# A change to a kernel

A Trainium2 kernel in Tile. Each change is traced through the code before it is run; then its result is given, and at the end why.

## The inputs

From the reference program:

~~~python
D_MODEL = 1024
BATCH = 1
SEQ = 1024
DEPTH = 1
DEC_BATCH = 8
DEC_SEQ = 8
PAST_LEN = 8192
PAGE_SIZE = 128
GROUP_W = D_MODEL // 4
MIX_W = 4 * GROUP_W
RET_HEADS = 4
RET_DK = GROUP_W // RET_HEADS
RET_DV = GROUP_W // RET_HEADS
RET_CHUNK = 64
ROPE_BASE = 10000.0
HG_HEADS = 4
HG_DK = GROUP_W // HG_HEADS
HG_DV = GROUP_W // HG_HEADS
HG_CHUNK = 16
HG_MIN_FORGET = 1e-30
SSD_HEADS = 4
SSD_HEADDIM = GROUP_W // SSD_HEADS
SSD_GROUPS = 2
SSD_STATE = 128
SSD_CONV = 4
SSD_CHUNK = 128
SSD_CONV_DIM = GROUP_W + 2 * SSD_GROUPS * SSD_STATE
S5_CH = 16
S5_GROUPS = GROUP_W // S5_CH
S5_STATE = 64
D_FF = 4 * D_MODEL
IN_COLS = 8 * GROUP_W + GROUP_W + SSD_CONV_DIM + SSD_HEADS + GROUP_W
EPS = 1e-6
kernel_name = 'hybrid_retention_hgrn2_ssd_s5_step'
_first_inputs = setup_inputs
_narrow_inputs = setup_inputs
~~~

The reference program's inputs, by name, type and shape:

~~~text
x_prompt: float32 [1, 1024, 1024]
x_sample: float32 [8, 8, 1024]
state_ret: float32 [1, 8, 4, 64, 64]
state_hgrn: float32 [1, 8, 4, 64, 64]
state_ssd: float32 [1, 8, 4, 128, 64]
state_ssd_conv: float32 [1, 8, 3, 768]
state_s5_re: float32 [1, 8, 16, 64]
state_s5_im: float32 [1, 8, 16, 64]
norm_mix: float32 [1, 1024]
w_in: float32 [1, 1024, 3332]
w_out: float32 [1, 1024, 1024]
hg_lb_logits: float32 [1, 256]
ssd_conv_w: float32 [1, 4, 768]
ssd_conv_b: float32 [1, 768]
ssd_dt_bias: float32 [1, 4]
ssd_a_log: float32 [1, 4]
ssd_d: float32 [1, 4]
ssd_norm: float32 [1, 256]
s5_a_re: float32 [1, 16, 64]
s5_a_im: float32 [1, 16, 64]
s5_log_dt: float32 [1, 16]
s5_b_re: float32 [1, 16, 64, 16]
s5_b_im: float32 [1, 16, 64, 16]
s5_c_re: float32 [1, 16, 16, 64]
s5_c_im: float32 [1, 16, 16, 64]
s5_d: float32 [1, 256]
s5_glu_w: float32 [1, 256, 256]
s5_glu_b: float32 [1, 256]
norm_mlp: float32 [1, 1024]
w_up: float32 [1, 1024, 4096]
w_down: float32 [1, 4096, 1024]
norm_final: float32 [1024]
~~~

## The kernel

This version passes the check below. Parts that the changes do not touch are left out, as marked.

~~~python
import math
from contextlib import ExitStack
import numpy as np
import concourse.bass as bass
import concourse.tile as tile
from concourse import mybir
from concourse._compat import with_exitstack
F32 = mybir.dt.float32
F32R = mybir.dt.float32r
I32 = mybir.dt.int32
U8 = mybir.dt.uint8
AF = mybir.ActivationFunctionType
OP = mybir.AluOpType
AX = mybir.AxisListType
PSUM = bass.MemoryType.PSUM
DRAM = bass.MemoryType.DRAM
NT = 1088
NP = 1024
TILES = [(t * 128, 128) for t in range(8)] + [(1024, 64)]
# ... lines 20 to 26 stand in the diff
IN_COLS = 3332
LOG_GAMMA = [math.log(1.0 - 2.0 ** (-5.0 - h)) for h in range(4)]
SEQ = ('qqqiiiiiii', 'BBBBiiBvvvBBvBvvBvvvBkkkkAAkkskkkxCxsBxxxsxxxxAsAAxxAssxxxxsAxxsAxxAAA', 'ooCoooooCooCCoCCooooooCooCoooCoooCooooooopppppppppCppppppppppppppppppppppppp')
ORDER = ([8, 0, 1, 2, 3, 4, 5, 6, 7], [0, 1, 2, 3, 4, 5, 6, 7, 8])
RW = 'tile'
PE_, PX_, PW_ = 2000, 0, 2000
BA, BT, BP = 2, 2, 2
NW, NSO, NSG = 9, 6, 2
RINGS = {'it': 4, 'scT': 2, 'qk': 2, 'ps': 2, 'qpk': 2, 'kh': 2, 'kst': 2, 'p0': 1, 'qh': 2, 'os': 2, 'sq': 1, 'mixt': 1,
         'ox': 1, 'S': 2, 'xbc': 2, 'qz': 2, 'z': 2, 'e': 2, 'smk': 1, 'v1': 1, 'v2': 1, 'xd': 1, 'btk': 1, 'y': 2,
         'csq': 1, 'cmix': 1, 'cox': 1, 'ST': 2}
NPL = 2
# ... lines 39 to 41 left out
def constants():
    c = {}
    p = np.arange(128)
    ident = np.eye(128, dtype=np.float32)
# ... lines 46 to 55 left out
    for t, (t0, n) in enumerate(TILES):
# ... lines 57 to 70 left out
    for pr in range(2):
        for par in range(2):
            g8[64 * par:64 * par + 64, pr] = math.exp(8 * LOG_GAMMA[2 * pr + par])
            g8[64 * par:64 * par + 64, 2 + pr] = math.exp(1024 * LOG_GAMMA[2 * pr + par])
    lev = np.zeros((128, 6, 64), np.float32)
    for i, hh in enumerate((32, 16, 8, 4, 2, 1)):
# ... lines 77 to 87 left out
    c['ident'] = ident
# ... lines 89 to 91 left out
def tile_hybrid_trunk(ctx: ExitStack, tc: tile.TileContext, I, O, C):
    nc = tc.nc
    V, S, G, T = nc.vector, nc.scalar, nc.gpsimd, nc.tensor
    def pool(name, bufs=1, **k):
        return ctx.enter_context(tc.tile_pool(name=name, bufs=bufs, **k))
    pers = pool('pers')
    sm_p = pool('sm', 2)
# ... lines 99 to 101 left out
    ps = psx.enter_context(tc.tile_pool(name='ps', bufs=2, space=PSUM))
    inp = ctx.enter_context(ExitStack())
    wp = inp.enter_context(tc.tile_pool(name='wp', bufs=1))
    st = inp.enter_context(tc.tile_pool(name='st', bufs=2))
    def early(n):
        return tc.high_priority(offset=n) if n >= 0 else tc.high_priority()
    def act(out, in_, func=AF.Copy, **k):
        S.activation(out, in_, func, **k)
    def tt(out, a, b, op, eng=None):
        (eng or V).tensor_tensor(out, a, b, op=op)
    def mul(out, a, b, eng=None):
        tt(out, a, b, OP.mult, eng)
    def add(out, a, b, eng=None):
        tt(out, a, b, OP.add, eng)
    def sub(out, a, b, eng=None):
        tt(out, a, b, OP.subtract, eng)
    def stt(out, a, s, b, op0, op1):
        V.scalar_tensor_tensor(out, a, s, b, op0=op0, op1=op1)
    def ts(out, a, s1, s2=None, op0=OP.mult, op1=None, eng=None):
        if op1 is None:
            (eng or V).tensor_scalar(out, a, s1, None, op0=op0)
        else:
            (eng or V).tensor_scalar(out, a, s1, s2, op0=op0, op1=op1)
    def bc(ap, shape):
        return ap.to_broadcast(shape)
    def rsqrt(out, src, scale, eps, shape):
        p, n = shape
        a = sm_p.tile([128, 16], F32, tag='rsa', name='rsa')[:p, :n]
        y = sm_p.tile([128, 16], F32, tag='rsy', name='rsy')[:p, :n]
        w = sm_p.tile([128, 16], F32, tag='rsw', name='rsw')[:p, :n]
        ts(a, src, scale, eps, OP.mult, OP.add)
        ts(y.bitcast(I32), a.bitcast(I32), -0.5, float(0x5f1ffff9), OP.mult, OP.add)
        mul(w, y, y)
        stt(w, a, -0.703952253 * 0.375, w, OP.mult, OP.mult)
        stt(y, w, 0.703952253 * 0.375 * 2.38924456, y, OP.add, OP.mult)
        mul(w, y, y)
        stt(w, w, 1.0 / 0.140625, a, OP.mult, OP.mult)
        stt(w, w, -10.0 / 3.0, w, OP.add, OP.mult)
        stt(out, w, 5.0, y, OP.add, OP.mult)
# ... lines 141 to 148 left out
    ident = pers.tile([128, 128], F32, name='ident')
    nc.sync.dma_start(ident, C['ident'])
    gate = sm_p.tile([128, 1], F32, name='gate', bufs=1)
# ... lines 152 to 157 left out
    for m in (128, 64, 8, 4, 2, 64, 1, 16):
        cut.append(small[:, o:o + m])
# ... lines 160 to 165 left out
    R1 = pers.tile([128, NT], F32, name='R1')
    gmlp = pers.tile([128, 8], F32, name='gmlp')
    one = pers.tile([128, 1], F32, name='one')
    HH = pers.tile([128, 8, NT], F32R, tag='HH', name='HH', bufs=1)
# ... lines 170 to 182 left out
    def load_x(t):
        t0, n = TILES[t]
        xt = XT[t]
        for hf in range(2):
            pt = ps.tile([128, 4, 128], F32, tag=('tr', 'pm')[hf], name='pt', bufs=2)
            for j in range(4):
                T.transpose(pt[:, j, :n], xt[:n, hf * 512 + j * 128:hf * 512 + (j + 1) * 128], ident[:n, :n])
            hi = HH[:, 4 * hf:4 * hf + 4, t0:t0 + n]
            act(hi, pt[:, :, :n])
            sub(HL[:, 4 * hf:4 * hf + 4, t0:t0 + n], pt[:, :, :n], hi.bitcast(F32))
        s2 = sm_p.tile([128, 2], F32, tag='s2', name='s2')
        junk = sg_('xj', (128, 2, 512), mybir.dt.bfloat16)
        for hf in range(2):
            act(junk[:n, hf], xt[:n, hf * 512:hf * 512 + 512], AF.Square, accum_out=s2[:n, hf:hf + 1])
        add(ss[:n, t:t + 1], s2[:n, 0:1], s2[:n, 1:2])
        rsqrt(rstd[:n, t:t + 1], ss[:n, t:t + 1], 1.0 / 1024, EPS, (n, 1))
        ts(nrstd[:n, t:t + 1], rstd[:n, t:t + 1], -1.0)
    def row_rstd():
        for a in range(0, 9, 4):
            pt = ps.tile([128, 4, 128], F32, tag='tr', name='pt', bufs=BT)
            m = min(4, 9 - a)
            for t in range(a, a + m):
                n = TILES[t][1]
                T.transpose(pt[:, t - a, :n], bc(rstd[:n, t:t + 1], [n, 128]), ident[:n, :n])
            w = sum(TILES[t][1] for t in range(a, a + m))
            act(R1[:, a * 128:a * 128 + w], pt.rearrange('p a b -> p (a b)')[:, :w])
    w_in = I['w_in'].rearrange('o k c -> (o k) c')
    def load_w(*cols):
        n = sum(m for _, m in cols)
        per = 2 if n <= 260 else 1
        out = []
        for k in range(0, 8, per):
# ... lines 215 to 222 left out
            with early(PW_):
                for j in range(per):
# ... lines 225 to 227 left out
                    out.append((hi[:, c], lo[:, c]))
# ... lines 229 to 231 left out
        acc = ps.tile([128, 512], F32, tag='acc', name='acc', bufs=BA)
# ... lines 233 to 240 left out
        acc = ps.tile([128, 512], F32, tag='acc', name='acc', bufs=BA)
# ... lines 242 to 249 left out
    def to_mix(g, t, y, tag):
        t0, n = TILES[t]
        pt = ps.tile([128, 4, 128], F32, tag='tr', name='pt', bufs=BT)
        for j in range(2):
            T.transpose(pt[:, j, :n], y[:n, j * 128:(j + 1) * 128], ident[:n, :n])
# ... lines 255 to 259 left out
    def per_head(ap, n):
        return bc(ap[:, :, None], [n, 4, 64])
# ... lines 262 to 267 left out
        acc = proj_tok(w, t, 512)
# ... lines 269 to 276 left out
        acc = proj_tok(w, t, 260)
# ... lines 278 to 283 left out
    def in_qk(w, t):
# ... lines 285 to 287 left out
        acc = proj_tok(w, t, 512)
        with early(PE_):
# ... lines 290 to 295 left out
            stt(qv[:n], av[:n], rs, bc(tab[:n, 0, :, None], [n, 256, 2]), OP.mult, OP.mult)
            add(qk[:n], qk[:n], tmp[:n].rearrange('p f e -> p (f e)'), eng=G)
            nc.sync.dma_start(scratch('qk', t, (128, 512))[:n], qk[:n])
    def in_qf(w, ci):
        a, n = CHUNKS[ci]
        d = scratch('qfk', ci, (128, 6, 384))
        for m in range(4):
            acc = proj_feat(w, m * 128, ci)
            with early(PE_):
                sg, o = sg_('xr'), so('qf')
                mul(o[:, :n], acc[:, :n], R1[:, a:a + n])
# ... lines 307 to 310 left out
                else:
# ... lines 312 to 314 left out
                    act(o[:, :n], o[:, :n], AF.Identity, scale=oml[:, b:b + 1], bias=low[:, b:b + 1])
# ... lines 316 to 338 left out
                pu = ps.tile([128, 4, 128], F32, tag='tr', name='pt', bufs=BT).rearrange('p a b -> p (a b)')
# ... lines 340 to 357 left out
        for _ in range(2):
# ... lines 359 to 363 left out
        pt = ps.tile([128, 4, 128], F32, tag='tr', name='pt', bufs=BT)
# ... lines 365 to 369 left out
    def group_A():
# ... lines 371 to 373 left out
        def tile_(t):
# ... lines 375 to 379 left out
            pt = ps.tile([128, 4, 128], F32, tag='tr', name='pt', bufs=BT)
# ... lines 381 to 400 left out
            else:
                def fin(h, r, sn, s0, pu):
# ... lines 403 to 410 left out
            for p in range(2):
                if 0 < t < 8:
                    T.matmul(po[:n, p * 128:p * 128 + 128], qT[:, p, :n], SBD[t % 2][:, p, :], start=False, stop=False,
                             skip_group_check=True)
# ... lines 415 to 439 left out
            sq = ring('sq', (128, 256))
# ... lines 441 to 451 left out
    def group_B():
# ... lines 453 to 462 left out
        def tile_(t):
# ... lines 464 to 486 left out
            f0, f1 = halves(f, 1)
            for hh in levels:
# ... lines 489 to 492 left out
                if hh == 1:
                    kh = key
                    mul(qhv, qzr, bc(f1[:, None], [128, 2, 2, nb, hh]))
                    pl, pr = halves(pre, 1)
# ... lines 497 to 501 left out
                else:
                    pl, pr = halves(pre, hh)
# ... lines 504 to 532 left out
            pt = ps.tile([128, 4, 128], F32, tag='tr', name='pt', bufs=BT)
# ... lines 534 to 547 left out
            else:
                def fin(h, r, sn, s0, pu):
# ... lines 550 to 577 left out
            sq = ring('sq', (128, 256))
# ... lines 579 to 589 left out
    def in_xbc():
# ... lines 591 to 600 left out
            pt = ps.tile([128, 4, 128], F32, tag='tr', name='pt', bufs=BT)
# ... lines 602 to 604 left out
        last = st.tile([128, 6, 27], F32, name='c_last', bufs=1)
# ... lines 606 to 642 left out
            pt = ps.tile([128, 4, 128], F32, tag='tr', name='pt', bufs=BT)
# ... lines 644 to 649 left out
    def group_C():
# ... lines 651 to 683 left out
        pb = ps.tile([128, 4, 128], F32, tag='tr', name='pt', bufs=BT).rearrange('p a b -> p (a b)')
# ... lines 685 to 700 left out
        pt = ps.tile([128, 4, 128], F32, tag='tr', name='pt', bufs=BT)
# ... lines 702 to 708 left out
        def tile_(t):
# ... lines 710 to 717 left out
            sc = ps.tile([128, 512], F32, tag='tr', name='c_sc', bufs=2)[:, None]
# ... lines 719 to 729 left out
            pt = ps.tile([128, 4, 128], F32, tag='tr', name='pt', bufs=BT)
# ... lines 731 to 744 left out
            if t == 8:
                def cs(shape):
                    return work['stage'].tile(list(shape), F32, tag='cs', name='cs', bufs=4)
                px = ps.tile([128, 512], F32, tag='tr', name='px', bufs=2)[:, None]
# ... lines 749 to 762 left out
                        pu = ps.tile([128, 4, 128], F32, tag='tr', name='pt', bufs=BT).rearrange('p a b -> p (a b)')
# ... lines 764 to 772 left out
                for p in range(2):
                    T.matmul(po[:64, 256 + p * 128:384 + p * 128], ox[:, p], ident, start=False, stop=False,
                             skip_group_check=True)
# ... lines 776 to 801 left out
            sq = ringc('csq', (128, 256))
# ... lines 803 to 814 left out
    low = pers.tile([128, 2], F32, name='b_low')
    oml = pers.tile([128, 2], F32, name='b_oml')
    def group_D(wu):
# ... lines 818 to 834 left out
        pt = ps.tile([128, 4, 128], F32, tag='tr', name='pt', bufs=BT)
# ... lines 836 to 939 left out
        qr, qi = nt(), nt()
# ... lines 941 to 962 left out
        mul(BB1, b1, gb(qr), eng=G)
        mul(bw, b2, gb(qi), eng=G)
        add(BB1, BB1, bw, eng=G)
        mul(BB2, b2, gb(qr), eng=G)
        mul(bw, b1, gb(qi), eng=G)
        sub(BB2, BB2, bw, eng=G)
# ... lines 969 to 974 left out
            pt = ps.tile([128, 4, 128], F32, tag='tr', name='pt', bufs=BT)
# ... lines 976 to 986 left out
        for i in range(2):
# ... lines 988 to 991 left out
            pt = ps.tile([128, 4, 128], F32, tag='tr', name='pt', bufs=BT)
            T.transpose(pt[:, 0, :], sn, ident)
            x = d2('d_s0', (128, 8, 16))
            act(x.rearrange('p b g -> p (b g)'), pt[:, 0, :])
            s0.append(x)
        ts(s0[1], s0[1], sgn)
        u_d = dram.tile([16, 16, 8, 136], F32, name='u_d')
        for m in range(2):
            uf = work['p'].tile([128, 8, 136], F32, tag='u8', name='d_u', bufs=2)
            for ci, (a, n) in enumerate(CHUNKS):
                acc = proj_feat(wu, m * 128, ci)
                mul(uf[:, :, a // 8:(a + n) // 8].rearrange('p t n -> p n t'),
                    acc[:, :n].rearrange('p (n t) -> p n t', t=8), R1[:, a:a + n].rearrange('p (n t) -> p n t', t=8))
# ... lines 1005 to 1007 left out
        mul(dsk, dsk, bc(dm[:, None, :], [128, 16, 16]), eng=G)
        UT = []
        for q in range(4):
# ... lines 1011 to 1013 left out
            UT.append(uT)
# ... lines 1015 to 1020 left out
        V.tensor_copy(T16c[:, :, 0], E[0][0])
        V.tensor_copy(T16s[:, :, 0], E[0][1])
        V.memset(T8c[:, :, 0], 1.0)
        V.memset(T8s[:, :, 0], 0.0)
        def double(c, s, w, m, e):
            ecb, esb = (bc(x[:, :, None], [128, 16, m]) for x in e)
# ... lines 1027 to 1029 left out
            sub(c[:, :, hi], c[:, :, hi], w[:, :, lo])
# ... lines 1031 to 1038 left out
        V.memset(pwr[:, 0, 7], 1.0)
        V.memset(pwr[:, 1, 7], 0.0)
        for t in range(7):
            act(pwr[:, :, t], pw[:, :, 6 - t])
        def outer(out, a, b, eng=None):
            mul(out, bc(a[:, :, None, :], [128, 4, 8, 16]), bc(b.rearrange('p t g -> p g t')[:, :, :, None], [128, 4, 8, 16]),
                eng=eng)
        def gelu(src, n, dst):
            y2, sg = d2('d_y2', (128, 512)), d2('d_sg', (128, 512))
            act(y2[:n], src[:n], AF.Square)
# ... lines 1049 to 1054 left out
        for q in range(4):
# ... lines 1056 to 1060 left out
            pf = ps.tile([128, 4, 128], F32, tag='tr', name='pt', bufs=BT)
            pk = ps.tile([128, 512], F32, tag='pm', name='d_pk', bufs=BP)
            for g in range(4):
                fg = ft[:, g].rearrange('p t c -> p (t c)')
                T.transpose(pf[:, g, :], fg, ident)
                T.matmul(pk[:, g * 16:g * 16 + 16], fg, C1[:, 4 * q + g], start=g == 0, stop=True, skip_group_check=True)
# ... lines 1067 to 1085 left out
            sub(c1v, c1v, twv)
# ... lines 1087 to 1089 left out
            for g in range(4):
                T.matmul(pw_[:, 0, g * 128:g * 128 + 128], fb[:, g, :128], UT[q][:, g, :128], start=g == 0, stop=True,
                         skip_group_check=True)
                T.matmul(pw_[:, 1, g * 128:g * 128 + 128], fb[:, g, 64:192], UT[q][:, g, :128], start=g == 0, stop=True,
                         skip_group_check=True)
# ... lines 1095 to 1100 left out
            for g in range(4):
                V.tensor_tensor_scan(zz[:, g, 1:129], bc(r8[:, 4 * q + g:4 * q + g + 1], [128, 128]), wt[:, g], 0.0,
# ... lines 1103 to 1114 left out
            for g in range(4):
# ... lines 1116 to 1118 left out
                T.matmul(py[:, c], UT[q][:, g, :128], MM[:, :, g, :], start=g == 0, stop=False, skip_group_check=True)
                T.matmul(py[:, c], cs[:, g, :128], ga, start=False, stop=False, skip_group_check=True)
                T.matmul(py[:, c], sn[:, g, :128], gb_, start=False, stop=True, skip_group_check=True)
                T.matmul(pys[:8, c], UT[q][:, g, 128:], MM[:, :, g, :], start=g == 0, stop=False, skip_group_check=True)
                T.matmul(pys[:8, c], s0[0][:, :, gg], ga, start=False, stop=True, skip_group_check=True)
            pws = ps.tile([128, 4, 128], F32, tag='tr', name='pt', bufs=BT)
            for g in range(4):
                T.matmul(pws[:, 0, g * 8:g * 8 + 8], fb[:, g, :128], UT[q][:, g, 128:], start=g == 0, stop=True,
                         skip_group_check=True)
# ... lines 1128 to 1135 left out
        pt = ps.tile([128, 4, 128], F32, tag='tr', name='pt', bufs=BT)
        T.transpose(pt[:16, 0, :], zl[:, 0], ident)
        T.transpose(pt[:16, 1, :], zl[:, 1], ident)
# ... lines 1139 to 1146 left out
        mul(sx, s0[0], bc(pw[:, 0, 7:8], [128, 8, 16]))
        add(sx, sx, sv)
        mul(s0[1], s0[1], bc(pw[:, 1, 7:8], [128, 8, 16]))
        add(sx, sx, s0[1])
        pt = ps.tile([128, 4, 128], F32, tag='tr', name='pt', bufs=BT)
        T.transpose(pt[:, 0, :], sx.rearrange('p b g -> p (b g)'), ident)
# ... lines 1153 to 1156 left out
        gw_ = [d2('d_glu', (128, 256)) for _ in range(2)]
# ... lines 1158 to 1165 left out
        for t in range(0, 8, 2):
            pt = ps.tile([128, 4, 128], F32, tag='tr', name='pt', bufs=BT)
            for i in range(2):
                for k in range(2):
                    T.transpose(pt[:, 2 * k + i, :], ygv[:, t + i, k * 128:k * 128 + 128], ident)
# ... lines 1171 to 1173 left out
        pt = ps.tile([128, 4, 128], F32, tag='tr', name='pt', bufs=BT)
        for t in range(8):
            for k in range(2):
                T.transpose(pt[:, k, t * 8:t * 8 + 8], ygsv[:, t, k * 128:k * 128 + 128], ident[:8, :8])
# ... lines 1178 to 1195 left out
    def spill_x():
        for k in range(8):
# ... lines 1198 to 1201 left out
            yield
    def each(f, n, *cols):
        w = load_w(*cols)
        for i in (range(n) if n < 9 else ORDER[0]):
            f(w, i)
            yield
    gens = {'s': spill_x(), 'A': group_A(), 'B': group_B(), 'C': group_C(), 'x': in_xbc(),
# ... lines 1209 to 1212 left out
    def run(seq):
        for k in seq:
            next(gens[k], None)
# ... lines 1216 to 1241 left out
    def load_mix(k, p, hi, lo):
        mf = p.tile([128, NT], F32, tag='mf', name='mf', bufs=2)
        nc.sync.dma_start(mf, mix_d[k])
        for a, n in CHUNKS:
            act(hi[:, a:a + n], mf[:, a:a + n])
            sub(lo[:, a:a + n], mf[:, a:a + n], hi[:, a:a + n].bitcast(F32))
    def load_out(d, ks, p, bufs=2):
# ... lines 1249 to 1261 left out
        sub(wlo, raw, whi.bitcast(F32))
        return whi, wlo
    def out_mm(acc, w, parts):
        for i, (hi, lo) in enumerate(parts):
            T.matmul(acc, w[0][:, i], hi, start=i == 0, stop=False)
            T.matmul(acc, w[0][:, i], lo, start=False, stop=False)
            T.matmul(acc, w[1][:, i], hi, start=False, stop=i == len(parts) - 1)
    LATE, EARLY = (4, 5), (6, 7, 2, 3, 0, 1)
    HF = pers.tile([128, 8, NT], F32, tag='HH', name='HF', bufs=1)
# ... lines 1271 to 1273 left out
    def out_early():
        with tc.tile_pool(name='o1', bufs=2, reuse_waits=RW) as o1:
            ML = o1.tile([128, 6, NT], F32R, name='ML', bufs=1)
            for i, k in enumerate(EARLY):
                load_mix(k, o1, HL[:, i], ML[:, i])
                yield
            for d in range(8):
                w = load_out(d, EARLY, o1)
                xk = o1.tile([128, NT], F32, tag='mf', name='xk', bufs=2)
                nc.sync.dma_start(xk, x_d[d])
                for a, n in CHUNKS:
                    acc = ps.tile([128, 512], F32, tag='acc', name='acc', bufs=BA)[:, :n]
                    out_mm(acc, w, [(HL[:, i, a:a + n], ML[:, i, a:a + n]) for i in range(6)])
                    add(HF[:, d, a:a + n], xk[:, a:a + n], acc)
                    yield
# ... lines 1289 to 1302 stand in the diff
            add(x1, x1, acc)
# ... lines 1304 to 1364 stand in the diff
    run(SEQ[2][:cut])
    xh = ctx.enter_context(tc.tile_pool(name='xh', bufs=1))
    XH = xh.tile([128, 2, 8, HALF], F32R, name='XH')
    XHF = XH.rearrange('p h k n -> p (h k n)')
    XLF = HL.rearrange('p k n -> p (k n)')
    XL = XLF.rearrange('p (h k n) -> p h k n', h=2, k=8)
    up = ctx.enter_context(ExitStack())
    up0 = up.enter_context(tc.tile_pool(name='up0', bufs=1, reuse_waits=RW))
    def pair():
        return up0.tile([128, 2, 288], F32, tag='cp', name='cp', bufs=5)
    def cp():
        return pair().rearrange('p a n -> p (a n)')[:, :HALF]
    def split(w, src, eng=None):
        act(w[:, 0], src)
        sub(w[:, 1], src, w[:, 0].bitcast(F32), eng=eng)
        return w
    def raw_up(j):
        out = []
        for h in range(2):
            raw = up0.tile([128, 4, 256], F32, tag='uraw', name='uraw', bufs=2)
            nc.scalar.dma_start(raw, w_up[h * 512:h * 512 + 512, j * 256:j * 256 + 256].rearrange('(a p) c -> p a c', p=128))
            out.append(raw)
# ... lines 1387 to 1397 left out
    pair()
    WP = [plain_up(0)]
# ... lines 1400 to 1402 left out
    upr = up.enter_context(tc.tile_pool(name='upr', bufs=1, reuse_waits=RW))
    WP += [plain_up(j) for j in range(1, NPL)]
    ps2 = pool('ps2', 4, space=PSUM, reuse_waits=RW)
    banks = [0]
    def bank(tag=None):
        banks[0] ^= 1
        return ps2.tile([128, 1024], F32, tag='acc%d' % (banks[0] if tag is None else tag), name='acc', bufs=2)
    def both(acc):
        return acc[:, 512 - PARTS[0][1]:512 + PARTS[1][1]]
# ... lines 1412 to 1414 left out
    def mms(acc, W, X, first):
        for i, (w, x) in enumerate(zip(W, X)):
            T.matmul(acc, w[0], x[0], start=first and i == 0, stop=False, skip_group_check=True)
            T.matmul(acc, w[0], x[1], start=False, stop=False, skip_group_check=True)
            T.matmul(acc, w[1], x[0], start=False, stop=i == len(W) - 1, skip_group_check=True)
    def wparts(W):
        return [(W[:, 0, k], W[:, 1, k]) for k in range(W.shape[2])]
    def htile():
        return upr.tile([128, 2, 576], F32, tag='h', name='h', bufs=4)
    def wforms(a11, a12, a21, a22, tmp, form, eng):
        s1, s2 = tmp()
        s3, s4 = tmp()
        yield form(a11, 0)
        yield form(a12, 1)
        add(s1, a21, a22, eng=eng[0])
        sub(s2, s1, a11, eng=eng[1])
        yield form(s2, 2)
        yield form(s1, 3)
        sub(s3, a11, a21, eng=eng[2])
        yield form(s3, 4)
        sub(s4, a12, s2, eng=eng[3])
        yield form(s4, 6)
        yield form(a22, 5)
    T3 = ctx.enter_context(tc.tile_pool(name='t3', bufs=1, side='right', reuse_waits=RW)).tile([128, 2, 4, HALF], F32R, name='T3')
    sums = {}
    def raw_x(c, kk):
        o, n = PARTS[c]
        xq = upr.tile([128, 5, 288], F32, tag='xq', name='xq', bufs=2)
        for h in range(2):
            nc.sync.dma_start(xq[:, 1 + 2 * h:3 + 2 * h, :n],
                              x1_d[kk + 4 * h].rearrange('p (s n) -> p s n', s=2)[:, :, o:o + n])
# ... lines 1446 to 1449 left out
    def sums_x(c):
        o, n = PARTS[c]
        for kk in range(4):
            xq = first_x.pop() if first_x else raw_x(c, kk)
            t3, b11, b12, b21, b22 = (xq[:, i, :n] for i in range(5))
            g0, g1 = (gmlp[:, k:k + 1] for k in (kk, kk + 4))
            act(b12, b12, scale=g0)
            act(b22, b22, scale=g1)
            sub(t3, b22, b12, eng=G if c else V)
            stt(b12, b11, ng[:, kk:kk + 1], b12, OP.mult, OP.add)
            sub(b22, b22, b12)
            stt(b21, b21, g1, b22, OP.mult, OP.subtract)
            if not sums:
                sums[0] = pers.tile([128, 2, 4, 2, HALF], F32R, tag='HH', name='T12', bufs=1)
            for w, t in ((sums[0][:, :, kk, :, o:o + n], xq[:, 2:5:2, :n]), (T3[:, :, kk, o:o + n], t3)):
                act(w[:, 0], t)
                sub(w[:, 1], t, w[:, 0].bitcast(F32))
# ... lines 1467 to 1510 stand in the diff
        if f == 4:
            return [tuple(T3[:, i, kk, o:o + n] for i in range(2)) for kk in range(4)]
        half, k0 = {0: (0, 0), 1: (0, 4), 5: (1, 0), 6: (1, 4)}[f]
        return [(XH[:, half, k, o:o + n], XL[:, half, k, o:o + n]) for k in range(k0, k0 + 4)]
    def stmp():
        s = upr.tile([128, 5, 288], F32, tag='xq', name='S', bufs=2).rearrange('p a b -> p (a b)')
        return [s[:, i * 512:i * 512 + 512].rearrange('p (a b) -> p a b', a=4) for i in range(2)]
    def up_raw(j):
        ra, rb = raw_up(j)
        return ra[:, :, :128], rb[:, :, :128], ra[:, :, 128:], rb[:, :, 128:]
    for j in range(NPL, 16):
        store = (nc.sync if j < 15 else nc.scalar).dma_start
        W = dict(zip(ORD, wforms(*up_raw(j), stmp, lambda src, f: wform(src), (G, G, V, G))))
        B, U = {}, {}
        hp = [upr.tile([128, 2, 576], F32, tag='h', name='h', bufs=4)[:, :, :HALF] for _ in range(4)]
        H = {1: hp[0][:, 0], 5: hp[0][:, 1], 4: hp[3][:, 0], 6: hp[3][:, 1]}
        for f in ORD:
            if FIRST[f]:
                B[BANK[f]] = bank()
            for o, n in PARTS:
                mms(both(B[BANK[f]])[:, o:o + n], wparts(W[f]), xform(f, o, n), FIRST[f])
            acc = both(B[BANK[f]])
            if f in (0, 2, 3):
                u = cp()
                act(u, acc)
                U[{0: 1, 2: 6, 3: 4}[f]] = u
                continue
            h = H[f]
            if f == 5:
# ... lines 1540 to 1548 stand in the diff
            stt(u, u, 0.0, R1[:, HALF:] if f in (4, 6) else R1[:, :HALF], OP.max, OP.mult)
            act(h, u, AF.Square)
            if f == 4:
                store(h_d[j, :, 6], h)
            elif f == 6:
# ... lines 1554 to 1560 stand in the diff
        return w_down[j * 256:(j + n) * 256, m * 256:m * 256 + 256].rearrange('(f p) c -> p f c', p=128)
    def blocks(raw):
        return raw[:, 0::2, :128], raw[:, 1::2, :128], raw[:, 0::2, 128:], raw[:, 1::2, 128:]
    def forms_down(raw, n, place, tmp, eng=G):
        a11, a12, a21, a22 = blocks(raw)
        s1, s2 = (tmp[:, i * n * 128:i * n * 128 + n * 128].rearrange('p (a b) -> p a b', a=n) for i in range(2))
        def form(src, eng=None):
            return split(place(n), src, eng)
        yield form(a11)
        yield form(a12)
        add(s1, a21, a22, eng=eng)
        sub(s2, s1, a11, eng=eng)
        yield form(s2)
        yield form(s1)
        sub(a21, a11, a21, eng=eng)
        yield form(a21)
        sub(a12, a12, s2, eng=eng)
        yield form(a12)
        yield form(a22)
    OUT = {0: (0, 0), 1: (0, 0), 2: (0, 1), 3: (1, 1), 4: (1, 1), 5: (1, 0), 6: (0, 1)}
    swap = [0]
    def down(X, ms, forms, fresh, hook=lambda f: None):
        swap[0] ^= 1
        B = {}
        for f in ORD:
            for m, W in zip(ms, forms):
                if FIRST[f]:
                    B[m, BANK[f]] = bank(swap[0] ^ (BANK[f] > 0))
                w, acc = next(W), both(B[m, BANK[f]])
                for o, n in PARTS:
                    mms(acc[:, o:o + n], wparts(w),
# ... lines 1592 to 1600 left out
    G2 = 2 * n0 * HALF
    T3F = T3.rearrange('p a b n -> p (a b n)')
    X = {}
    with early(AHEAD):
        raws = []
        for m in range(2):
            raw = up0.tile([128, 4, 256], F32, tag='uraw', name='uraw', bufs=2)
            nc.sync.dma_start(raw, down_ap(0, n0, m))
            raws.append(raw)
        for f, place in zip(ORD, (XLF[:, :G2], XLF[:, G2:2 * G2], XHF[:, :G2], XHF[:, G2:2 * G2], T3F[:, :G2], XLF[:, 3 * G2:],
                                  XHF[:, 3 * G2:])):
            X[f] = place.rearrange('p (q j n) -> p q j n', q=2, j=n0)
            st = upr.tile([128, 5, 288], F32, tag='xq', name='hs', bufs=2).rearrange('p a b -> p (a b)')
            st = st[:, :n0 * HALF].rearrange('p (j n) -> p j n', j=n0)
            nc.sync.dma_start(st, h_d[:n0, :, f].rearrange('j p n -> p j n'))
            split(X[f], st)
    for m, eng in enumerate((V, G)):
        W = forms_down(raws[m], n0, lambda n: wring()[:, :, :n], ACC[:, 6 + m, 0], eng)
        if m == 0:
            with early(AHEAD):
                W = iter(list(W))
        down(X, (m,), [W], True)
    up.close()
# ... lines 1624 to 1629 stand in the diff
        nc.sync.dma_start(raw, down_ap(j, n, m))
# ... lines 1631 to 1638 stand in the diff
        for i in range(n):
            st = staged()
            nc.sync.dma_start(st, h_d[j + i, :, f])
            act(w[:, 0, i], st)
            sub(w[:, 1, i], st, w[:, 0, i].bitcast(F32))
        return w
    j = 0
    for g, n in enumerate(GROUPS[:-1]):
        n1 = GROUPS[g + 1]
        Y = {}
        def hook(f):
            Y[f] = hform(j + n, n1, f)
        for ms in ((0, 1), (2, 3)):
            if g + ms[0]:
                down(X, ms, [down_w(j, n, m) for m in ms], g == 0, hook if 3 in ms else lambda f: None)
            if g in (2, 3):
                for d in (2 * g + (0 if 0 in ms else -4), 2 * g + (1 if 0 in ms else -3)):
                    for h in range(2):
                        x1 = staged()
                        nc.sync.dma_start(x1, x1_d[d, :, h * HALF:h * HALF + HALF])
                        add(ACC[:, d, h], ACC[:, d, h], x1, eng=G)
        X = Y
# ... lines 1661 to 1663 left out
    cut6 = [t[:, G2 + i * 512:G2 + i * 512 + 512].rearrange('p (q a b) -> p q a b', q=2, a=2)
            for t in (H1, H2, H3) for i in range(2)]
    W2 = [list(down_w(j, n, 2))]
    it = iter(cut6)
    def place(n):
        w = next(it, None)
        return dn.tile([128, 2, 3, 128], F32R, tag='wd', name='wd', bufs=8)[:, :, :n] if w is None else w
    W2.append(list(down_w(j, n, 3, place)))
# ... lines 1672 to 1674 left out
    nf = [staged()[:, :512] for _ in range(2)]
    for e in range(2):
        nc.sync.dma_start(nf[e], row_bc(I['norm_final'], 1024)[:, e * 512:e * 512 + 512])
    def square(v, n):
        sq = dn.tile([128, 768], F32, tag='S', name='sq', bufs=2)[:, :576].rearrange('p (a b) -> p a b', a=2)[:, :, :n]
        act(sq, v, AF.Square)
        return sq
    def start_sum(c):
        o, n = PARTS[c]
        s = fin[:, c, :, :n]
        act(s, ACC[:, 0, :, o:o + n], AF.Square)
# ... lines 1686 to 1688 left out
    def last(c, s):
        o, n = PARTS[c]
        B = {}
        rest = []
        for f in ORD:
            if FIRST[f]:
                B[BANK[f]] = bank()
            acc = B[BANK[f]][:, 512 - n:512 + n]
            for i in range(2):
                mms(acc[:, i * n:i * n + n], wparts(W2[i][f]),
# ... lines 1699 to 1702 left out
            if f in (1, 4, 6):
                sq = square(v, n)
                for i in range(2):
                    add(s[:, h], s[:, h], sq[:, i], eng=G)
            if f == 5:
                rest.append(square(v, n))
        return rest
    def finish(c, s, rest):
        o, n = PARTS[c]
        pieces = [(h, q, 128) for h in range(2) for q in (0, 128)]
        if n > 256:
            pieces += [(h, 256, n - 256) for h in range(2)]
        pr = bank()
        rf = sm_p.tile([128, 6], F32, tag='rg', name='rf')
        G.memset(rf, 1.0)
        for i, (h, q, m) in enumerate(pieces):
            col = pr[:m, i:i + 1]
            T.matmul(col, s[:, h, q:q + m], one, start=i == 0, stop=h == 1, skip_group_check=True)
            if h == 0:
                for e in range(2):
                    T.matmul(col, rest[0][:, e, q:q + m], one, start=False, stop=e == 1, skip_group_check=True)
        V.tensor_copy(rf[:, :4], pr[:, :4])
        if n > 256:
            V.tensor_copy(rf[:n - 256, 4:], pr[:n - 256, 4:6])
        rsqrt(rf, rf, 1.0 / 1024, EPS, (128, 6))
        for i, (h, q, m) in enumerate(pieces):
            turn[0] ^= 1
            yt = dn.tile([128, 6, 256], F32, tag='draw%d' % turn[0], name='yt', bufs=1)[:, :4].rearrange('p a b -> p (a b)')
            pt = bank()
            for d in range(8):
                T.transpose(pt[:m, d * 128:d * 128 + 128], ACC[:, d, h, o + q:o + q + m], ident)
            t0 = h * HALF + o + q
            r = min(m, NP - t0)
            for e in range(2):
                cs = slice(e * 512, e * 512 + 512)
                if c == 1 and (2 * i + e) % 3 == 1:
                    act(yt[:m, cs], pt[:m, cs], scale=rf[:m, i:i + 1])
                    mul(yt[:m, cs], yt[:m, cs], nf[e][:m], eng=G)
                else:
                    stt(yt[:m, cs], pt[:m, cs], rf[:m, i:i + 1], nf[e][:m], OP.mult, OP.mult)
# ... lines 1743 to 1746 left out
    rest = last(0, tot[0])
    rest1 = last(1, tot[1])
    finish(0, tot[0], rest)
# ... lines 1750 to 1759 left out
def kernel(**inputs):
    import concourse.bacc as _bacc
    from concourse.bass_utils import run_bass_kernel_spmd as _run
# ... lines 1763 to 1772 left out
    for i, (name, shape) in enumerate(_OUTS):
# ... lines 1774 to 1778 left out
~~~

## The check

Each version is built for the chip and then run in the instruction-level simulator with its race detector on. The run must end, and the outputs must be finite and agree with the reference within bounds. A version can fail by a data race, a semaphore race, a deadlock, NaN or inf, wrong values, a read of memory that it has not written, or a refusal by the build. The simulator fills memory that was never written with NaN and refuses most reads of bytes that still belong to an earlier tile. Tile gives a tile its slot at its first write; tiles of one tag take their slots in the order in which the code first writes them, while other ready work may be reordered; a deadlock over slots is found when the kernel is built.

## Change 1, to the kernel above

~~~diff
--- before.py
+++ after.py
@@ -20,7 +20,7 @@
 CHUNKS = [(0, 384), (384, 384), (768, 320)]
 HALF = 544
 PARTS = [(0, 288), (288, 256)]
-QS = [(0, 288), (544, 288), (832, 256), (288, 256)]
+QS = [(544, 288), (0, 288), (832, 256), (288, 256)]
 EPS = 1e-6
 COL = {'rq': 0, 'rk': 256, 'rv': 512, 'rg': 768, 'hq': 1024, 'hf': 1280, 'hi': 1536, 'hgate': 1792,
        'sz': 2048, 'sxbc': 2304, 'sdt': 3072, 'su': 3076}
@@ -1289,14 +1289,13 @@
     x1_d = dram.tile([8, 128, NT], F32, name='x1_d')
     h_d = dram.tile([16, 128, 7, HALF], F32, name='h_d')
     w_up, w_down = I['w_up'][0], I['w_down'][0]
-    sums_of = {}
     def out_late():
         MH2, ML2 = work['late']
         ws = [load_out(d, LATE, late, 8) for d in range(8)]
         G.memset(one, 1.0)
         nc.sync.dma_start(gmlp, I['norm_mlp'].rearrange('o (k p) -> p (o k)', p=128))
         yield
-        def rest(qi, d, acc, s):
+        def rest(qi, d, acc):
             a, n = QS[qi]
             half, o = a // HALF, a % HALF
             x1 = HF[:, d, a:a + n]
@@ -1304,61 +1303,66 @@
             hi, g = XH[:, half, d, o:o + n], gmlp[:, d:d + 1]
             act(hi, x1, scale=g)
             low = XL[:, half, d, o:o + n], x1, g, hi.bitcast(F32), OP.mult, OP.subtract
-            lows.append(low) if half and d >= 4 else stt(*low)
+            if qi >= 2:
+                lows.append(low)
+            elif qi == 0 and d >= 4:
+                lows0.append(low)
+            else:
+                stt(*low)
             if d % 2:
-                x1 = HF[:, d - 1:d + 1, a:a + n]
-                nc.sync.dma_start(x1_d[d - 1:d + 1, :, a:a + n].rearrange('k p n -> p k n'), x1)
-                sq = s if d == 1 else pair()
-                act(sq[:, :, :n], x1, AF.Square)
-                if d > 1:
-                    add(s[:, :, :n], s[:, :, :n], sq[:, :, :n], eng=G)
-        def norm(qi, s, psum):
-            a, n = QS[qi]
-            pieces = [(q, min(128, n - q)) for q in range(0, n, 128)]
-            pr = psum('pr')
-            rc = sm_p.tile([128, 3], F32, tag='rf', name='rf')
-            G.memset(rc, 1.0)
-            for i, (q, m) in enumerate(pieces):
-                for e in range(2):
-                    T.matmul(pr[:m, i:i + 1], s[:, e, q:q + m], one, start=i == 0 and e == 0, stop=e == 1,
-                             skip_group_check=True)
-            V.tensor_copy(rc[:, :2], pr[:, :2])
-            if len(pieces) > 2:
-                V.tensor_copy(rc[:32, 2:3], pr[:32, 2:3])
-            rsqrt(rc, rc, 1.0 / 1024, EPS, (128, 3))
-            for _ in range(4):
-                yield
-            pt = psum('pt')
-            for i, (q, m) in enumerate(pieces):
-                T.transpose(pt[:, i * 128:i * 128 + m], bc(rc[:m, i:i + 1], [m, 128]), ident[:m, :m])
-            act(R1[:, a:a + n], pt[:, :n])
-        def tr_tile(name):
-            return ps.tile([128, 4, 128], F32, tag='tr', name=name, bufs=BT).rearrange('p a b -> p (a b)')
-        lows = []
-        last, behind = None, iter(())
+                nc.sync.dma_start(x1_d[d - 1:d + 1, :, a:a + n].rearrange('k p n -> p k n'), HF[:, d - 1:d + 1, a:a + n])
+        last, lows0 = None, []
         for u in range(32):
             qi, d = u // 8, u % 8
             a, n = QS[qi]
-            if d == 0:
-                s = pair()
             acc = ps.tile([128, 512], F32, tag=('acc', 'pm')[u % 2], name='acc', bufs=BA)[:, :n]
             out_mm(acc, ws[d], [(MH2[:, i, a:a + n], ML2[:, i, a:a + n]) for i in range(2)])
             if last:
                 rest(*last)
                 if qi == 2 and d < 4:
-                    stt(*lows.pop(0))
-            if d == 2 and qi:
-                behind = norm(qi - 1, sums_of[qi - 1], tr_tile)
-            next(behind, None)
-            if d == 0:
-                sums_of[qi] = s
-            last = qi, d, acc, s
+                    stt(*lows0.pop(0))
+            last = qi, d, acc
             yield
         rest(*last)
-        for low in lows:
-            stt(*low)
         yield
-        yield from norm(3, s, lambda name: bank()[:, :512])
+    lows = []
+    def squares(qi):
+        a, n = QS[qi]
+        s = pair()
+        for d in range(0, 8, 2):
+            sq = pair() if d else s
+            act(sq[:, :, :n], HF[:, d:d + 2, a:a + n], AF.Square)
+            if d:
+                add(s[:, :, :n], s[:, :, :n], sq[:, :, :n], eng=G)
+        return s
+    def factors(*parts):
+        pieces = [(QS[qi][0], s, q, min(128, QS[qi][1] - q)) for qi, s in parts for q in range(0, QS[qi][1], 128)]
+        k = len(pieces)
+        pr = bank()
+        rc = sm_p.tile([128, 6], F32, tag='rf', name='rf')[:, :k]
+        for i, (a, s, q, m) in enumerate(pieces):
+            for e in range(2):
+                T.matmul(pr[:m, i:i + 1], s[:, e, q:q + m], one, start=i == 0 and e == 0, stop=e == 1,
+                         skip_group_check=True)
+        if any(m < 128 for *_, m in pieces):
+            G.memset(rc, 1.0)
+        for i, (a, s, q, m) in enumerate(pieces):
+            if m < 128:
+                V.tensor_copy(rc[:m, i:i + 1], pr[:m, i:i + 1])
+            elif i == 0 or pieces[i - 1][3] < 128:
+                V.tensor_copy(rc[:, i:i + 2], pr[:, i:i + 2])
+            elif i > 1 and pieces[i - 2][3] == 128:
+                V.tensor_copy(rc[:, i:i + 1], pr[:, i:i + 1])
+        rsqrt(rc, rc, 1.0 / 1024, EPS, (128, k))
+        yield
+        pt = bank()
+        for c, (qi, _) in enumerate(parts):
+            a, n = QS[qi]
+            for i, (b, s, q, m) in enumerate(pieces):
+                if b == a:
+                    T.transpose(pt[:, c * 512 + q:c * 512 + q + m], bc(rc[:m, i:i + 1], [m, 128]), ident[:m, :m])
+            act(R1[:, a:a + n], pt[:, c * 512:c * 512 + n])
+        yield
     gens['o'] = out_early()
     gens['p'] = out_late()
     cut = SEQ[2].rindex('o') + 1
@@ -1467,44 +1471,69 @@
             h, l = XH[:, 1, kk, o:o + n], XL[:, 1, kk, o:o + n]
             act(h, b21)
             sub(l, b21, h.bitcast(F32))
+    for _ in gens['p']:
+        pass
     hs = {}
-    for a, n in QS:
+    def plain(a, n, j):
         half, c = a // HALF, int(n == 256)
         o = PARTS[c][0]
-        if half:
-            next(gens['p'], None)
-        if a == QS[2][0]:
-            for _ in gens['p']:
-                pass
-        for j in range(NPL):
-            acc = bank()
-            for i in range(2):
-                for h in range(2):
-                    mms(acc[:, 512 - n + i * n:512 + i * n], wparts(WP[j][i][h]),
-                        [(XH[:, half, k, o:o + n], XL[:, half, k, o:o + n]) for k in range(4 * h, 4 * h + 4)], h == 0)
-            acc = acc[:, 512 - n:512 + n]
-            r = pair().rearrange('p a n -> p (a n)')[:, :2 * n]
-            stt(r.rearrange('p (i n) -> p i n', i=2), acc.rearrange('p (i n) -> p i n', i=2), 0.0,
-                bc(R1[:, None, a:a + n], [128, 2, n]), OP.max, OP.mult)
-            if j not in hs:
-                hs[j] = [htile() for _ in range(2)]
-            h2, t4 = (t[:, :, :2 * n].rearrange('p h (i n) -> p h i n', i=2) for t in hs[j])
-            act(hs[j][0][:, half, :2 * n], r, AF.Square)
-            (h11, h21), (h12, h22) = ([h2[:, h, i] for i in range(2)] for h in range(2))
-            if half == 0:
-                nc.sync.dma_start(h_d[j, :, 0:2, o:o + n], h2[:, 0])
-            else:
-                nc.sync.dma_start(h_d[j, :, 6, o:o + n], h22)
-            if half != c:
-                sub(t4[:, 0, 1], h12, h11, eng=G)
-                sub(t4[:, 0, 0], h22, t4[:, 0, 1], eng=G)
-                sub(t4[:, 1, 0], h22, h12, eng=G)
-                sub(t4[:, 1, 1], h21, t4[:, 0, 0], eng=G)
-                for h in range(2):
-                    nc.sync.dma_start(h_d[j, :, 2 + 2 * h:4 + 2 * h, o:o + n], t4[:, h])
-                del hs[j]
-        if half:
-            sums_x(c)
+        acc = bank()
+        for i in range(2):
+            for h in range(2):
+                mms(acc[:, 512 - n + i * n:512 + i * n], wparts(WP[j][i][h]),
+                    [(XH[:, half, k, o:o + n], XL[:, half, k, o:o + n]) for k in range(4 * h, 4 * h + 4)], h == 0)
+        return acc[:, 512 - n:512 + n]
+    def plain_out(a, n, j, acc):
+        half, c = a // HALF, int(n == 256)
+        o = PARTS[c][0]
+        r = acc if a == QS[0][0] else pair().rearrange('p a n -> p (a n)')[:, :2 * n]
+        if j not in hs:
+            hs[j] = [htile() for _ in range(2)]
+        h2, t4 = (t[:, :, :2 * n].rearrange('p h (i n) -> p h i n', i=2) for t in hs[j])
+        stt(r.rearrange('p (i n) -> p i n', i=2), acc.rearrange('p (i n) -> p i n', i=2), 0.0,
+            bc(R1[:, None, a:a + n], [128, 2, n]), OP.max, OP.mult)
+        act(hs[j][0][:, half, :2 * n], r, AF.Square)
+        (h11, h21), (h12, h22) = ([h2[:, h, i] for i in range(2)] for h in range(2))
+        if half == 0:
+            nc.sync.dma_start(h_d[j, :, 0:2, o:o + n], h2[:, 0])
+        else:
+            nc.sync.dma_start(h_d[j, :, 6, o:o + n], h22)
+        if half == 0:
+            sub(t4[:, 0, 1], h12, h11, eng=G)
+            sub(t4[:, 0, 0], h22, t4[:, 0, 1], eng=G)
+            sub(t4[:, 1, 0], h22, h12, eng=G)
+            sub(t4[:, 1, 1], h21, t4[:, 0, 0], eng=G)
+            for h in range(2):
+                nc.sync.dma_start(h_d[j, :, 2 + 2 * h:4 + 2 * h, o:o + n], t4[:, h])
+            del hs[j]
+    first = []
+    for j in range(NPL):
+        acc = plain(*QS[0], j)
+        hs[j] = [htile() for _ in range(2)]
+        r = hs[j][0][:, QS[0][0] // HALF, :2 * QS[0][1]]
+        act(r, acc, AF.Relu)
+        first.append(r)
+    f0 = factors(*((qi, squares(qi)) for qi in range(2)))
+    next(f0)
+    for low in lows:
+        stt(*low)
+    acc0 = plain(*QS[1], 0)
+    next(f0)
+    acc1 = plain(*QS[1], 1)
+    for j in range(NPL):
+        plain_out(*QS[0], j, first[j])
+        plain_out(*QS[1], j, (acc0, acc1)[j])
+    f1 = factors(*((qi, squares(qi)) for qi in range(2, 4)))
+    next(f1)
+    sums_x(0)
+    acc0 = plain(*QS[2], 0)
+    next(f1)
+    acc1 = plain(*QS[2], 1)
+    for j in range(NPL):
+        plain_out(*QS[2], j, (acc0, acc1)[j])
+    sums_x(1)
+    for j in range(NPL):
+        plain_out(*QS[3], j, plain(*QS[3], j))
     def xform(f, o, n):
         if f in (2, 3):
             return [tuple(sums[0][:, q, kk, 3 - f, o:o + n] for q in range(2)) for kk in range(4)]
@@ -1540,9 +1569,9 @@
                 r = cp()
                 stt(r, acc, 0.0, R1[:, :HALF], OP.max, OP.mult)
                 act(h, r, AF.Square)
-                store(h_d[j, :, 0:2], hp[0])
+                nc.sync.dma_start(h_d[j, :, 0:2], hp[0])
                 sub(hp[2][:, 1], h, hp[1][:, 0])
-                store(h_d[j, :, 4:6], hp[2])
+                nc.sync.dma_start(h_d[j, :, 4:6], hp[2])
                 continue
             u = U[f]
             add(u, u, acc)
@@ -1554,7 +1583,7 @@
                 t2, t1 = hp[1][:, 0], hp[1][:, 1]
                 sub(t1, h, H[1], eng=G)
                 sub(t2, H[4], t1, eng=G)
-                store(h_d[j, :, 2:4], hp[1])
+                nc.sync.dma_start(h_d[j, :, 2:4], hp[1])
                 sub(hp[2][:, 0], H[4], h, eng=G)
     ACC = pers.tile([128, 8, 2, HALF], F32, tag='HH', name='ACC', bufs=1)
     def down_ap(j, n, m):
@@ -1624,6 +1653,13 @@
     dn = pool('dn', 1, reuse_waits=RW)
     SZ = 2 * 3 * HALF
     turn = [0]
+    for i in range(2):
+        dn.tile([128, 6, 256], F32, tag='draw%d' % i, name='draw', bufs=1)
+    dn.tile([128, 768], F32, tag='S', name='S', bufs=2)
+    dn.tile([128, 2, 3, 128], F32R, tag='wd', name='wd', bufs=8)
+    dn.tile([128, HALF], F32, tag='hs', name='hs', bufs=4)
+    fin = dn.tile([128, 2, 2, 288], F32, name='fin')
+    H1, H2, H3 = T3F[:, :SZ], dn.tile([128, SZ], F32R, name='H2'), dn.tile([128, SZ], F32R, name='H3')
     def down_w(j, n, m, place=lambda n: dn.tile([128, 2, 3, 128], F32R, tag='wd', name='wd', bufs=8)[:, :, :n]):
         turn[0] ^= 1
         raw = dn.tile([128, 6, 256], F32, tag='draw%d' % turn[0], name='draw', bufs=1)[:, :2 * n]
@@ -1631,8 +1667,6 @@
         return forms_down(raw, n, place, dn.tile([128, 768], F32, tag='S', name='S', bufs=2))
     def staged():
         return dn.tile([128, HALF], F32, tag='hs', name='hs', bufs=4)
-    H1, H2, H3 = T3F[:, :SZ], dn.tile([128, SZ], F32R, name='H2'), dn.tile([128, SZ], F32R, name='H3')
-    fin = dn.tile([128, 2, 2, 288], F32, name='fin')
     PLACES = [H2, H3, XLF[:, :SZ], XHF[:, :SZ], H1, XLF[:, 2 * G2:2 * G2 + SZ], XHF[:, 2 * G2:2 * G2 + SZ]]
     def hform(j, n, f):
         w = PLACES[ORD.index(f)][:, :2 * n * HALF].rearrange('p (q j n) -> p q j n', q=2, j=n)
~~~

### Trace

1. Inventory in diff order.
 - `QS` swaps its first two entries.
 - `out_late` loses `s`, `norm`, `tr_tile` and `sums_of`. Low parts go to `lows` (qi 2, 3) or `lows0` (qi 0, d>=4).
 - New `squares` uses tag `cp`. New `factors` uses `bank()`, tag `rf` and R1.
 - The `QS` loop becomes `plain`/`plain_out` with a fixed order, and the `h` tiles hold a Relu result.
 - Three stores move from `store` to `nc.sync`.
 - Pool `dn` gets unwritten tile calls, and `fin`, H2 and H3 are requested earlier.

2. Generator length. `out_late` yields once after setup, 32 times in the loop and once after `rest(*last)`, the same 34 positions as before the old `norm(3)`. Could `ps.tile` now be called after `ps2` exists? The loop's tiles come at the same yields as before, and the removed tail was the only part that called `bank()`. `for _ in gens['p']: pass` therefore runs nothing that the old code did not already have by then, if the hidden call in lines 1400-1402 steps it through all 34.

3. XL aliasing. XL is a view of HL, and XL[:,1,d>=4] starts at element 8*544+4*544 = 6528 = 6*1088, that is HL[:,6:8]. MH2 is possibly there; its lines are left out. Suppose it is.
 - The qi 0 lows (544,288), d 4..7, write offsets 6528 + 0, 544, 1088, 1632, each 288 long. These are columns 0:288 and 544:832 of both MH2 rows.
 - They are popped when `qi == 2 and d < 4`. Columns 544:832 were read in qi 0 and 0:288 in qi 1. The remaining reads are 832:1088 and 288:544, which are disjoint.
 - At u=8, `rest` for (0,7) appends the fourth entry, so four pops match four entries.
 - qi 1 has half 0 and writes XL below 4352.
 - Everything in qi 2 and 3 waits in `lows` until all matmuls are emitted.
 No value is overwritten before its read.

4. `lows` is assigned after `def out_late` but before any `next`, so the closure resolves. `for low in lows` rebinds `low`, the persistent tile used by `in_qf`. Does `in_qf` run afterwards? It was needed for the mix data that `out_early` has consumed, so the rebinding comes too late to matter.

5. `squares`: HF is read for d = 0, 2, 4, 6. The first square lands in `s`, and three others are added. HF already holds x1 after `add(x1, x1, acc)`, and nothing later changes it. Tag `cp` has 5 slots. Two calls make 8 tiles, of which s0 and s1 stay live and each sq is freed by its add. Even if a tile waits for s0, the readers of s0 are matmuls i=0..2, which do not need the later sq. No cycle appears.

6. `factors` for qi 0, 1. Pieces are 128,128,32,128,128,32, so k=6.
 - Copies: i=0 takes columns 0:2; i=1 takes none; i=2 takes rows :32 of column 2; i=3 takes 3:5, since piece 2 is short; i=4 takes none, since piece 2 is not 128; i=5 takes rows :32. All columns are covered, and each full copy reads columns written with m=128.
 - Rows 32.. of columns 2 and 5 come from `G.memset(rc, 1.0)`, which precedes the copies.
 For qi 2, 3 there are four pieces of 128: i=0 takes 0:2, i=1 none, i=2 takes column 2, i=3 takes column 3. No memset is made and none is needed.

7. PSUM bits in `pr`. The only start is i=0, e=0 with m=128, which clears the bank in all four quadrants. By the Trainium skill's PSUM page, the later first writes find their bits clear and overwrite, and e=1 adds. Each column belongs to one piece, so the per-quadrant bit setting hits no neighbour. `one` is set by `G.memset` in setup.

8. `pt`: offsets c*512+q with q up to 256 and m 32 end at 800 of 1024, and no transpose crosses a bank. These are transposes, nothing accumulates, and clearing is harmless. `b == a` selects the right pieces because the starts differ. The act copies n=288 columns, all written (128+128+32). For n=256, two pieces cover it.

9. Bank rotation. There are twelve calls alternating acc1, acc0, two slots each: Q0j0, Q0j1, pr, Q1j0, pt, Q1j1, pr', Q2j0, pt', Q2j1, Q3j0, Q3j1.
 - pt needs Q0j0, read by the Relu emitted already.
 - Q1j1 needs Q0j1, also read by a Relu.
 - Q2j0 needs Q1j0, read by `plain_out` before it.
 - Q3j1 needs Q2j0, read before it.
 No holder is waiting for its successor. The tile takes 4 KiB, so four tiles fill 16 KiB as before.

10. `plain_out` Q0. `first[j]` is hs[j][0][:,1,:576]. The stt works in place with max and R1, then Square goes onto the same bytes with identical patterns. R1 for 544:832 comes from the second `next(f0)`, emitted earlier. h22 is stored. Then Q1 (half 0) squares into [:,0], and all of h11, h21, h12, h22 exist before the four subs. t4[0,1] is written before t4[0,0], and that before [1,1]. `del hs[j]` lets Q2 take new tiles. Tag `h` has 4 slots and two `j` pairs fill them; they are freed by DMAs already emitted. For Q2, half 1 comes first through `pair()`, and Q3 finishes it. h_d columns o:o+n are 0:288 and then 288:544, for all seven forms.

11. When is XH/XL half 1 overwritten by `sums_x`? `sums_x(0)` changes columns 0:288 of half 1 (kk 0..3). Their plain readers, Q0, are emitted before it. `sums_x(1)` changes 288:544, after both Q2 `plain` calls. The Q3 plain uses half 0. The `lows` stts on these columns come before either, and before Q2's matmuls, so `hi` is still the original value.

12. T12 shares tag HH with HF, bufs 1. Its first write is in `sums_x(0)`. The last HF readers are the x1_d DMAs, `lows` and `squares(3)`, and `squares` is evaluated as an argument before `next(f1)`, hence earlier in the code. The release has no later accessor. x1_d for c=1 is written in `out_late`, before `raw_x(1, ..)`. The preloaded `first_x` sits in left-out lines; if it holds c=0 data, its writers are qi 0 and 1, long emitted.

13. Stores on `nc.sync` move data in the same direction between the same memories; Tile waits on data, so the queue choice orders nothing that is relied on. Relu is a ScalarE read of PSUM and a write to SBUF, legal. The `rf` tile grows from 12 to 24 bytes, small.

14. `dn`: the unwritten calls take no slot, since one is given at first write; `pair()` alone is the same shape of call. Tags, sizes and counts match the later ones (draw 6x256, S 768, wd, hs HALF), so the total is unchanged and only placement order moves. `fin`, H2 and H3 are defined before `PLACES`.

15. Weighing. No fault was followed to failure. The riskiest new access is the deferred low-part write into HL beside MH2 and before `sums_x`; `if qi >= 2: lows.append(low)` with the loop `for low in lows: stt(*low)` ahead of `plain(*QS[2], 0)` closes it. The in-place Relu staging is closed by the order of `next(f0)` before `plain_out`. The remaining doubt lies in left-out lines and slot scheduling. The forecast is a pass.

Verdict before the run: it passes the check (chance of passing: 86 in 100).

### Result

The version passed the check.

## Why change 1 passed

A near version read memory that it had not written, or went out of bounds:

~~~text
RuntimeError: Attempt to read data for sbuf tensor h_8345 (id: 1178) accessed memory that's potentially conflicting with
  - h_7877 (line 1427, id: 1143)
~~~

From that version to this one:

~~~diff
--- before.py
+++ after.py
@@ -1499,5 +1499,5 @@
         else:
             nc.sync.dma_start(h_d[j, :, 6, o:o + n], h22)
-        if half == c:
+        if half == 0:
             sub(t4[:, 0, 1], h12, h11, eng=G)
             sub(t4[:, 0, 0], h22, t4[:, 0, 1], eng=G)
~~~

The easiest place to break is the guard in `plain_out`, `if half == 0:`. It chooses when the four `sub` lines read both halves of the `h` tile and when `del hs[j]` drops the pair. With the new `QS`, each column part visits half 1 first: (544, 288) then (0, 288), and (832, 256) then (288, 256). Half 0 is therefore always the second visit, when `h11`, `h21`, `h12` and `h22` are all written.

The near version had `if half == c:`. It holds at (0, 288), where both are 0, so the first part is right. It also holds at (832, 256), where both are 1. There the tile is fresh and only half 1 has been squared, so `sub(t4[:, 0, 1], h12, h11, eng=G)` reads an `h11` that nobody wrote. Tag `h` has four slots, so those bytes still belong to an older `h` tile. That matches the message: a read of `h_8345` conflicts with `h_7877`. The message names only the two tiles; that `h11` is the operand follows from the code. The rule comes from the code (write before read) and from the check, which refuses a read of an earlier tile's bytes.

On a chip. No chip run of this version is shown, and a pass in the simulator leaves that open.

The trace in hindsight. The forecast was right. Step 10 decided it: it follows half 1 then half 0 for both parts and finds all four blocks written before the subtractions. It never quotes or tests the guard `if half == 0:` at (832, 256), the visit where the near version broke, and step 15 ranks the deferred low parts as riskiest instead. The recounts hold: 34 yields, offset 6528, twelve bank calls, 800 of 1024 columns, six and four pieces. Step 3 supposes where `MH2` lies, and steps 2 and 12 lean on left-out lines for what has run by then and for `first_x`. The pass settles those doubts for the simulator, and also the slot scheduling doubt of step 15.

To carry over. When a change reorders the visits that fill two halves of a shared tile, evaluate the guard on the combining code for every visit in the new order, and check that it fires only after both halves of that same tile are written.
